# A change to a kernel

A Trainium2 kernel in Tile. Each change is traced through the code before it is run; then its result is given, and at the end why.

## The inputs

From the reference program:

~~~python
D_MODEL = 1024
BATCH = 1
SEQ = 1024
DEPTH = 2
DEC_BATCH = 8
DEC_SEQ = 16
PAST_LEN = 128
CHUNK = 64
EPS = 1e-6
A_WIDTH = 256
A_GROUPS = 4
A_GDIM = A_WIDTH // A_GROUPS
A_CHUNK = 128
B_WIDTH = 256
B_KW = 31
C_HEADS = 8
C_NOPE = 64
C_ROPE = 32
C_VDIM = 64
C_QRANK = 256
C_KVRANK = 128
C_WIDTH = C_HEADS * C_VDIM
ROPE_THETA = 10000.0
Q_BLOCK = 128
MEM_LEN = 256
MEM_HEADS = 4
MEM_HDIM = 128
MEM_WIDTH = MEM_HEADS * MEM_HDIM
D_FF = 4 * D_MODEL
IN_WIDTH = 2 * A_WIDTH + 2 * B_WIDTH + C_QRANK + C_KVRANK + C_ROPE
MIX_WIDTH = A_WIDTH + B_WIDTH + C_WIDTH
kernel_name = 'hybrid_streaming_encoder_step'
~~~

The reference program's inputs, by name, type and shape:

~~~text
x_prompt: float32 [1, 1024, 1024]
x_sample: float32 [8, 16, 1024]
mem_prompt: float32 [1, 256, 1024]
cache_mla_latent: float32 [2, 8, 128, 128]
cache_mla_krope: float32 [2, 8, 128, 32]
cache_conv: float32 [2, 8, 30, 256]
cache_mem_k: float32 [2, 8, 256, 4, 128]
cache_mem_v: float32 [2, 8, 256, 4, 128]
norm_mix_g: float32 [2, 1024]
w_in: float32 [2, 1024, 1440]
a_norm_g: float32 [2, 256]
a_ws: float32 [2, 4, 128, 128]
a_bs: float32 [2, 4, 128]
b_dw_w: float32 [2, 31, 256]
b_dw_b: float32 [2, 256]
b_ln_g: float32 [2, 256]
b_ln_b: float32 [2, 256]
c_qa_g: float32 [2, 256]
c_w_uq: float32 [2, 256, 768]
c_kva_g: float32 [2, 128]
c_w_ukv: float32 [2, 128, 1024]
c_qn_g: float32 [2, 64]
c_qr_g: float32 [2, 32]
c_kn_g: float32 [2, 64]
c_kr_g: float32 [2, 32]
w_out: float32 [2, 1024, 1024]
norm_mem_g: float32 [2, 1024]
mem_norm_g: float32 [2, 1024]
w_mq: float32 [2, 1024, 512]
w_mk: float32 [2, 1024, 512]
w_mv: float32 [2, 1024, 512]
w_mo: float32 [2, 512, 1024]
m_q_g: float32 [2, 128]
m_k_g: float32 [2, 128]
norm_ffn_g: float32 [2, 1024]
w_ff1: float32 [2, 1024, 4096]
w_ff2: float32 [2, 4096, 1024]
~~~

## The kernel

This version passes the check below. Parts that the changes do not touch are left out, as marked.

~~~python
import bisect
import heapq
import math
from contextlib import contextmanager
import numpy as np
import concourse.bass as bass
import concourse.tile as tile
from concourse import bacc, mybir
from concourse.bass_utils import run_bass_kernel_spmd
F32 = mybir.dt.float32
F32R = mybir.dt.float32r
AF = mybir.ActivationFunctionType
ALU = mybir.AluOpType
AX = mybir.AxisListType
EPS = 1e-6
NEG = -1e30
L = 2
D = 1024
T = 1152
CW = 384
NCH = 3
N_G, N_S = 6, 1
GROUPS = 3
CO = (2, 0, 1)
NT = 9
NPR = 4
DFF = 4096
NB = DFF // 256
W_F = 21000
W_R = 36048
KEEP = 6144
BIAS = 400.0
RAW_F = 4096
W_RAW = 2048
W_T = 1664
C_NMIX, C_NMEM, C_NFFN, C_MEMN, C_LNG, C_QG, C_KG = 0, 8, 16, 24, 32, 34, 35
C_QA, C_TAP, C_CB, C_LNB, C_MQG = 36, 38, 100, 102, 104
NCOL = 105
B_AN, B_KVA, B_QR, B_QRS, B_KR, B_KRS, B_MK = 0, 256, 384, 416, 448, 480, 512
B_BS = 640
NBC = 896
K_ID, K_M1024, K_M256, K_NH, K_NE, K_EPS, K_SM, K_CM = 0, 128, 256, 384, 400, 406, 407, 431
NK = 433
K_TRIL, K_COS, K_SIN = 433, 561, 849
# ... lines 45 to 51 left out
    half = 16
# ... lines 53 to 71 left out
class Buf:
    def __init__(self, arena, lo, n):
        self.arena, self.lo, self.n = arena, lo, n
        self.ap = arena.ap[:, lo:lo + n]
    def v(self, *dims):
        names = "abcdef"[:len(dims)]
        n = 1
        for d in dims:
            n *= d
        return self.ap[:, 0:n].rearrange("p (" + " ".join(names) + ") -> p " + " ".join(names), **dict(zip(names, dims)))
    def free(self):
        self.arena.release(self)
class Halves:
    def __init__(self, bh, bl):
        self.bufs, self.h, self.l, self.done = (bh, bl), bh.ap, bl.ap, 0.0
    def free(self):
        for b in self.bufs:
            b.free()
class Rows:
    def __init__(self, bufs, n):
        self.bufs, self.n = bufs, n
    def h(self, k, s=slice(None)):
        return self.bufs[k].ap[:, 0:self.n][:, s]
    def l(self, k, s=slice(None)):
        return self.bufs[k].ap[:, self.n:2 * self.n][:, s]
    def free(self):
        for b in self.bufs:
            b.free()
class Arena:
    def __init__(self, enc, ap, lo, hi, name):
        self.enc, self.ap, self.name = enc, ap, name
        self.segs = [(lo, hi, 0.0)]
        self.used, self.peak = 0, 0
    def find(self, n, end=0):
        now = self.enc.now()
        best = None
        i, segs = 0, self.segs
        while i < len(segs):
            j = i
            while j + 1 < len(segs) and segs[j + 1][0] == segs[j][1]:
                j += 1
            lo, hi = segs[i][0], segs[j][1]
            if hi - lo >= n:
                starts = {lo, hi - n}
                for s in segs[i:j + 1]:
                    if s[0] + n <= hi:
                        starts.add(s[0])
                    if s[1] - n >= lo:
                        starts.add(s[1] - n)
                for a in sorted(starts):
                    t = max(s[2] for s in segs[i:j + 1] if s[0] < a + n and s[1] > a)
                    left = min(a - lo, hi - a - n)
                    key = (-a,) if end > 0 else (a,) if end < 0 else (max(t - now, 0.0), left > 0, hi - lo, left, a)
                    if best is None or key < best[0]:
                        best = (key, a, t)
            i = j + 1
        return best
    def fits(self, n):
        run, end = 0, None
        for a, b, _ in self.segs:
            run = run + (b - a) if a == end else b - a
            end = b
            if run >= n:
                return True
        return False
    def left(self):
        return sum(b - a for a, b, _ in self.segs)
    def alloc(self, n, end=0):
        best = self.find(n, end)
        if best is None:
            raise MemoryError(f"{self.name}: {n} words wanted, used {self.used}, free {self.segs}")
        _, lo, t = best
        out = []
        for a, b, s in self.segs:
            if a < lo:
                out.append((a, min(b, lo), s))
            if b > lo + n:
                out.append((max(a, lo + n), b, s))
        self.segs = sorted(x for x in set(out) if x[1] > x[0])
        self.used += n
        self.peak = max(self.peak, self.used)
        b = Buf(self, lo, n)
        b.t = t
        self.enc.after(t)
        return b
    def release(self, buf):
        self.used -= buf.n
        self.segs = sorted(self.segs + [(buf.lo, buf.lo + buf.n, self.enc.last())])
class Thread:
    def __init__(self, gen, prio, tc, seq, name):
        self.gen, self.prio, self.tc, self.pe, self.seq, self.name, self.cond = gen, prio, tc, 0.0, seq, name, None
SPECIAL = {AF.Exp: "L", AF.Ln: "L", AF.Gelu: "G", AF.Tanh: "G"}
SETS = {"L": "natural_log_exp_and_others", "G": "gelu_and_others"}
class Enc:
    def __init__(self, tc, io, psg, pss, arena_f, arena_r, dram):
        self.tc, self.nc, self.io = tc, tc.nc, io
        self.psg, self.pss = psg, pss
        self.e = {"PE": 0.0, "DMA": 0.0}
        self.busy = {"ACT": [], "DVE": [], "POOL": []}
        self.threads, self.events, self.seq = [], {}, 0
        self.cur = Thread(None, 0, 0.0, 0, "start")
        self.gfree, self.sfree = [0.0] * N_G, [0.0] * N_S
        self.F = Arena(self, arena_f, 0, W_F, "F")
        self.AR = Arena(self, arena_r, 0, W_R, "R")
        self.table, self.table_ins, self.table_ops = None, None, []
        self.yscr, self.xscr, self.kvscr = dram
    def now(self):
        return max(self.e["PE"], self.cur.tc)
    def last(self):
        return max(self.cur.tc, self.cur.pe)
    def after(self, t):
        self.cur.tc = max(self.cur.tc, t)
    def gap(self, eng, t, cost):
        b = self.busy[eng]
        i = bisect.bisect_right(b, (t, math.inf))
        if i and b[i - 1][1] > t:
            t = b[i - 1][1]
        while i < len(b) and b[i][0] < t + cost:
            t = max(t, b[i][1])
            i += 1
        return t, i
    def op(self, eng, cost, lat=90.0):
        th = self.cur
        if eng == "PE":
            fin = max(self.e["PE"], th.tc) + cost
            self.e["PE"] = fin
            th.pe = fin + 170.0
        elif eng == "DMA":
            fin = max(self.e[eng], th.tc, th.pe) + cost
            self.e[eng] = fin
            th.tc = fin + lat
        else:
            t, i = self.gap(eng, max(th.tc, th.pe), cost)
            b = self.busy[eng]
            b.insert(i, (t, t + cost))
            if len(b) > 400:
                del b[:200]
            th.tc = t + cost + lat
    @contextmanager
    def fork(self):
        th = self.cur
        tc, pe = th.tc, th.pe
        yield
        th.side = max(th.tc, th.pe)
        th.tc, th.pe = tc, pe
    def spawn(self, gen, prio, name, tc=None):
        self.seq += 1
        t = Thread(gen, prio, self.last() if tc is None else tc, self.seq, name)
        self.threads.append(t)
        return t
    def plan(self):
        while self.threads:
            run = [t for t in self.threads if t.cond is None or t.cond()]
            if not run:
                raise RuntimeError("stuck: " + ", ".join(t.name for t in self.threads)
                                   + f" F {self.F.used} {self.F.segs} R {self.AR.used} {self.AR.segs}")
            now = self.e["PE"]
            ready = [t for t in run if t.tc <= now]
            th = min(ready, key=lambda t: (t.prio, t.seq)) if ready else min(run, key=lambda t: (t.tc, t.prio, t.seq))
            self.cur, th.cond = th, None
            try:
                th.cond = next(th.gen)
            except StopIteration:
                self.threads.remove(th)
    def set(self, *name, t=None):
        self.events[name] = self.last() if t is None else t
    def wait(self, *name):
        while name not in self.events:
            yield lambda: name in self.events
        if self.events[name] > self.cur.tc:
            self.after(self.events[name])
            yield
    def A(self, arena, n, end=0, keep=None):
        ok = lambda: arena.fits(n) and (keep is None or arena.left() - n >= keep())
        while not ok():
            yield ok
        b = arena.alloc(n, end)
        if b.t > self.e["PE"]:
            yield
        return b
    def rows(self, arena, k):
        bs = []
        for _ in range(k):
            b = yield from self.A(arena, 2 * CW, 1)
            bs.append(b)
        return Rows(bs, CW)
    def pair(self, n, end=0, keep=None):
        bh = yield from self.A(self.AR, n, end, None if keep is None else lambda: keep() + n)
        bl = yield from self.A(self.AR, n, end)
        return Halves(bh, bl)
    def _slot(self, free):
        if self.cur.tc > self.e["PE"]:
            yield
        while not free:
            yield lambda: bool(free)
        t = heapq.heappop(free)
        if t > self.cur.tc:
            self.after(t)
            yield
    def G(self):
        yield from self._slot(self.gfree)
        return self.psg.tile([128, 512], F32, name="g", tag="g")
    def S(self):
        yield from self._slot(self.sfree)
        return self.pss.tile([128, 1024], F32, name="s", tag="s")
    def RG(self):
        heapq.heappush(self.gfree, self.last())
    def RS(self):
        heapq.heappush(self.sfree, self.last())
    @staticmethod
    def n(ap):
        n = 1
        for d in ap.shape[1:]:
            n *= d
        return n
    @staticmethod
    def psum(ap):
        return ap.tensor.space == bass.MemoryType.PSUM if hasattr(ap.tensor, "space") else False
    def act(self, out, in_, func, bias=None, scale=None, accum_out=None):
        kw = {}
        c = self.n(in_) / 1.2 + 90.0
        for k, x in (("bias", bias), ("scale", scale)):
            if x is not None:
                kw[k] = x
                c += 0.0 if isinstance(x, float) else 60.0
        if accum_out is not None:
            kw["accum_out"] = accum_out
            c += 93.0
        kind = SPECIAL.get(func)
        if kind and kind != self.table:
            p = self.nc.scalar.preload_act_table_set(SETS[kind])
            for o in self.table_ops + ([self.table_ins] if self.table_ins else []):
                self._order(p, o)
            self.table, self.table_ins, self.table_ops = kind, p, []
            self.op("ACT", 1300.0)
        i = self.nc.scalar.activation(out, in_, func, **kw)
        if kind:
            self._order(i, self.table_ins)
            self.table_ops.append(i)
        self.op("ACT", c)
    def _order(self, a, b):
        self.tc.add_manual_dep(
            a.ins, b.ins.name,
            mybir.DependencyInfo(mybir.DependencyClass.NoSync, mybir.DependencyReason.DATA),
            reason="table order")
    def acopy(self, out, in_):
        self.nc.scalar.copy(out, in_)
        self.op("ACT", self.n(out) / 1.2 + 90.0)
    def vtt(self, out, a, b, op):
        self.nc.vector.tensor_tensor(out=out, in0=a, in1=b, op=op)
        self.op("DVE", self.n(out) / 0.96 + 66.0)
    def ptt(self, out, a, b, op):
        self.nc.gpsimd.tensor_tensor(out=out, in0=a, in1=b, op=op)
        n = self.n(out)
        self.op("POOL", n * 2.1 + 147.0 if op != ALU.pow else n * 165.0 + 298.0)
    def pick(self, cd, cp, bias=0.0):
        t = max(self.cur.tc, self.cur.pe)
        return self.gap("DVE", t, cd)[0] + cd + bias <= self.gap("POOL", t, cp)[0] + cp
    def tt(self, out, a, b, op, bias=0.0):
        n = self.n(out)
        (self.vtt if self.pick(n / 0.96 + 66, n * 2.1 + 147, bias) else self.ptt)(out, a, b, op)
    def scl(self, x, s):
        n = self.n(x)
        t = max(self.cur.tc, self.cur.pe)
        e = lambda eng, c: self.gap(eng, t, c)[0] + c
        ends = (e("ACT", n / 1.2 + 152), e("DVE", n / 1.92 + 130) + BIAS, e("POOL", n * 1.15 + 130) + 100)
        if ends[0] == min(ends):
            self.act(x, x, AF.Copy, scale=s)
        elif ends[1] == min(ends):
            self.vts(x, x, s, None, ALU.mult)
        else:
            self.pts(x, x, s, 0.0, ALU.mult, ALU.add)
    def vts(self, out, a, s1, s2, o0, o1=None, fast=True):
        kw = dict(op0=o0)
        if o1 is not None:
            kw["op1"] = o1
        self.nc.vector.tensor_scalar(out, a, s1, s2, **kw)
        self.op("DVE", self.n(out) / (1.92 if fast else 0.96) + (66.0 if isinstance(s1, float) else 128.0))
    def pts(self, out, a, s1, s2, o0, o1):
        self.nc.gpsimd.tensor_scalar(out, a, s1, s2, op0=o0, op1=o1)
        self.op("POOL", self.n(out) * 1.15 + 130.0)
    def ts(self, out, a, s1, s2, o0, o1):
        n = self.n(out)
        (self.vts if self.pick(n / 1.92 + 66, n * 1.15 + 130) else self.pts)(out, a, s1, s2, o0, o1)
    def stt(self, out, a, s, b, o0, o1):
        self.nc.vector.scalar_tensor_tensor(out, a, s, b, op0=o0, op1=o1)
        self.op("DVE", self.n(out) / 0.96 + (66.0 if isinstance(s, float) else 128.0))
    def red(self, out, in_, op, **kw):
        self.nc.vector.tensor_reduce(out, in_, axis=AX.X, op=op, **kw)
        self.op("DVE", self.n(in_) / 0.96 + 66.0)
    def recip(self, x):
        self.nc.vector.reciprocal(x, x)
        self.op("DVE", 70.0 + 8.0 * self.n(x))
    def vset(self, ap, val):
        self.nc.vector.memset(ap, val)
        self.op("DVE", 75.0)
    def pset(self, ap, val):
        self.nc.gpsimd.memset(ap, val)
        self.op("POOL", self.n(ap) * 0.6 + 80.0)
    def dma(self, out, in_):
        self.nc.sync.dma_start(out, in_)
        n = self.n(out) * out.shape[0] * 4
        self.op("DMA", 60.0 + n / 220.0, 1900.0)
    def dma_r(self, out, in_):
        self.dma(out.bitcast(F32), in_.bitcast(F32))
    def mm(self, out, a, b, start, stop, rate=1.0, **kw):
        self.nc.tensor.matmul(out, a, b, start=start, stop=stop, **kw)
        n = self.n(b)
        if a.dtype == F32R:
            c = n * 0.4236 if n > 128 else 213.0
        else:
            c = 4 * max(n, 54) * 0.4236
        self.op("PE", c * rate)
    def mm3(self, out, ah, al, bh, bl, start, stop):
        self.mm(out, ah, bh, start, False)
        self.mm(out, ah, bl, False, False)
        self.mm(out, al, bh, False, stop)
    def tr(self, out, in_):
        self.nc.tensor.transpose(out, in_, self.ident)
        self.op("PE", 109.0)
    def split(self, h, l, src, ps=False):
        n = self.n(src)
        t = max(self.cur.tc, self.cur.pe)
        ca, cd = n / 1.2 + 90, n / (0.96 if ps else 1.92) + 66
        if self.gap("ACT", t, ca)[0] + ca <= self.gap("DVE", t, cd)[0] + cd:
            self.acopy(h, src)
        else:
            self.nc.vector.tensor_copy(h, src)
            self.op("DVE", n / (0.96 if ps else 1.92) + 66.0)
        (self.vtt if ps else self.tt)(l, src, h.bitcast(F32), ALU.subtract)
    def split_scaled(self, h, l, src, g):
        self.act(h, src, AF.Copy, scale=g)
        self.stt(l, src, g, h.bitcast(F32), ALU.mult, ALU.subtract)
    def tmp(self, n):
        return self.TF.alloc(n)
    def sm(self, n):
        if self.smp + n > self.SM.n:
            self.smp = 0
        a = self.SM.ap[:, self.smp:self.smp + n]
        self.smp += n
        return a
    def col(self, l, c):
        return self.cols.ap[:, l * NCOL + c:l * NCOL + c + 1]
    def w_jobs(self):
        io, j = self.io, []
        mkv = lambda l: [((n, l), io[n][l, i], 1024, None) for n in ("mk", "mv") for i in range(4)]
        for l in range(L):
            for i in range(4):
                j.append((("fm", l), io["wfm"][l, i], 1024, None))
            if l == 0:
                for i in range(L):
                    j += mkv(i)
            for i in range(4):
                j.append((("y", l), io["wy"][l, i], 832, None))
            for i in range(4, 6):
                j.append((("fm", l), io["wfm"][l, i], 1024, None))
            for i in range(2):
                j.append((("x", l), io["wx"][l, i], 1024, None))
            for i in range(NPR):
                j.append((("qk", l), io["wqk"][l, i], 640, None))
            for i in range(8):
                j.append((("wo", l), io["wo"][l, i], 1024, ("qkv", l, 3)))
            for i in range(4):
                j.append((("mq", l), io["mq"][l, i], 1024, None))
            for i in range(4):
                j.append((("mo", l), io["mo"][l, i], 1024, ("mq1", l)))
            for b in range(NB + 1):
                if b < NB:
                    for i in range(2):
                        j.append((("w1", l), io["w1"][l, 2 * b + i], 1024, None))
                if b > 0:
                    for i in range(2):
                        j.append((("w2", l), io["w2"][l, 2 * (b - 1) + i], 1024, None))
        return j
    def raw(self, n):
        ok = lambda: self.RAW.fits(n) or self.F.fits(RAW_F)
        while not ok():
            yield ok
        t = [a.find(m)[2] if a.fits(m) else math.inf for a, m in ((self.RAW, n), (self.F, RAW_F))]
        return (self.RAW if t[0] <= max(t[1], self.e["DMA"]) else self.F).alloc(n)
    def loader(self):
        for i, (name, src, n, gate) in enumerate(self.w_jobs()):
            if gate:
                yield from self.wait(*gate)
            while self.w_out >= self.w_lim:
                yield lambda: self.w_out < self.w_lim
            b = yield from self.pair(n, -1, lambda: self.keep)
            if i:
                raw = yield from self.raw(n)
                self.dma(raw.ap, src)
            else:
                raw = self.w_first
                self.after(raw.done)
            self.loads += 1
            yield
            self.split(b.h, b.l, raw.ap)
            raw.free()
            b.done = self.cur.tc
            self.wq.setdefault(name, []).append(b)
            self.w_out += 1
            self.cur.tc = max(self.e["DMA"] - 4000.0, 0.0)
            yield
    def W(self, *name):
        while not self.wq.get(name):
            yield lambda: bool(self.wq.get(name))
        b = self.wq[name].pop(0)
        self.w_out -= 1
        if b.done > self.cur.tc:
            self.after(b.done)
            yield
        return b
    def ssq(self, acc, x, first):
        if first:
            self.act(acc.ap, x, AF.Square)
        else:
            t = self.tmp(acc.n)
            self.act(t.ap, x, AF.Square)
            self.tt(acc.ap, acc.ap, t.ap, ALU.add)
            t.free()
    def rstd(self, r, ms):
        a = self.tmp(self.n(ms))
        self.act(r, ms, AF.Ln, bias=self.eps)
        self.act(r, r, AF.Exp, scale=-0.5)
        self.act(a.ap, r, AF.Square)
        self.stt(a.ap, ms, EPS, a.ap, ALU.add, ALU.mult)
        self.stt(r, a.ap, 3.0, r, ALU.subtract, ALU.mult)
        a.free()
    def small_rstd(self, ss, ne):
        self.ptt(ss, ss, ne, ALU.add)
        self.ptt(ss, ss, self.nhalf[:, 0:self.n(ss)], ALU.pow)
    def pow_rstd(self, ss, scale):
        n = self.n(ss)
        self.pts(ss, ss, scale, EPS, ALU.mult, ALU.add)
        self.ptt(ss, ss, self.nhalf[:, 0:n], ALU.pow)
# ... lines 506 to 544 left out
    def use(self, *name):
        while name not in self.events:
            yield lambda: name in self.events
        return self.events[name]
    def start(self):
        nc, io, F = self.nc, self.io, self.F
        self.cols, self.bcb = F.alloc(NCOL * L), F.alloc(NBC)
        self.kc = F.alloc(NK)
        k = self.kc.ap
        self.ident = k[:, K_ID:K_ID + 128]
        self.m1024 = k[:, K_M1024:K_M1024 + 128]
        self.m256 = k[:, K_M256:K_M256 + 128]
        self.nhalf = k[:, K_NH:K_NH + 16]
        self.ne = k[:, K_NE:K_NE + 6]
        self.eps = k[:, K_EPS:K_EPS + 1]
        self.tabs = F.alloc(576)
        tf = F.alloc(W_T)
        self.TF = Arena(self, F.ap, tf.lo, tf.lo + tf.n, "T")
        raw = F.alloc(W_RAW)
        self.RAW = Arena(self, F.ap, raw.lo, raw.lo + raw.n, "RAW")
        self.SM, self.smp = F.alloc(256), 0
        self.w_lim = 6
        self.wq, self.w_out, self.keep, self.loads = {}, 0, 9216, 0
        self.acc, self.xn, self.r, self.rt = {}, [None] * NCH, [None] * NCH, [None] * NCH
        self.rts = F.alloc(3 * NCH).ap
        self.XF = [None] * NCH
        gains = [self.cols.ap[:, l * NCOL:(l + 1) * NCOL] for l in range(L)]
        self.ahead(gains[0], io["cols"][0])
        self.fetch_x(0, (0, 1))
        self.w_first = self.RAW.alloc(1024)
        self.w_first.done = self.ahead(self.w_first.ap, io["wfm"][0, 0])
        self.fetch_x(0, (2, 3))
        self.ahead(k, io["kc"][:, 0:NK])
        self.ahead(gains[1], io["cols"][1])
        for g in gains:
            cl = lambda a, b, r=slice(None): g[r, a:b]
            for c, f in ((cl(0, C_NMEM), -0.5), (cl(C_NMEM, C_NFFN), 0.5), (cl(C_NFFN, C_QG), -0.5),
                         (cl(C_QG, C_KG, slice(0, 64)), math.sqrt(64.0 / 96.0)),
                         (cl(C_QG, C_KG, slice(64, 96)), math.sqrt(32.0 / 96.0)),
                         (cl(C_KG, C_QA, slice(0, 64)), 8.0)):
                with self.fork():
                    self.after(3000.0 if g is gains[0] else 14000.0)
                    self.vts(c, c, f, None, ALU.mult)
        self.spawn(self.first_x(), 0, "first_x", 0.0)
        self.spawn(self.loader(), 0, "loader", 0.0)
        self.spawn(self.dense(), 8, "dense", 0.0)
        self.plan()
    def ahead(self, out, in_):
        with self.fork():
            self.cur.tc = self.cur.pe = 0.0
            self.dma(out, in_)
        return self.cur.side
    def fetch_x(self, c, parts):
        if self.XF[c] is None:
            self.XF[c] = self.F.alloc(3072)
        for p in parts:
            k = 2 * p
            t = self.ahead(self.XF[c].ap[:, k * CW:(k + 2) * CW], self.io["x"][c, :, k * CW:(k + 2) * CW])
            self.set("x", c, k, t=t)
            self.set("x", c, k + 1, t=t)
    def first_x(self):
        for c in range(NCH):
            if c:
                while self.loads < 4:
                    yield lambda: self.loads >= 4
                self.fetch_x(c, range(4))
            x = self.XF[c].v(8, CW)
            a = self.F.alloc(CW)
            self.acc[(0, C_NMIX, c)] = a
            for k in range(8):
                yield from self.wait("x", c, k)
                self.ssq(a, x[:, k], k == 0)
            self.set("acc", 0, C_NMIX, c)
        mem = yield from self.A(self.F, 2048)
        t = self.ahead(mem.ap, self.io["mem"])
        self.spawn(self.mem_kv(mem), 9, "mem_kv", t)
    def mem_kv(self, mem):
        io, F = self.io, self.F
# ... lines 623 to 641 left out
        self.cur.tc = t0
# ... lines 643 to 700 left out
        self.keep = 6 * T
        self.w_lim = 4
# ... lines 703 to 738 left out
    def dense(self):
        for c in range(NCH):
            self.spawn(self.norm(0, c, C_NMIX, "drop"), 1, f"norm{c}")
        for l in range(L):
            self.l = l
            yield from self.mixer_in(l)
            yield from self.mixer_out(l)
            yield from self.cross(l)
            yield from self.ffn(l)
    def prod(self, ps, n, w, rhs, nk):
        for k in range(nk):
            ks = slice(k * 128, k * 128 + 128)
            h, lo = rhs(k)
            self.mm3(ps[:, 0:n], w.h[:, ks], w.l[:, ks], h, lo, k == 0, k == nk - 1)
            if k % 3 == 2:
                yield
    def fm(self, w, c):
        ps = yield from self.G()
        d = self.xn[c]
        yield from self.prod(ps, CW, w, lambda k: (d.h(k), d.l(k)), 8)
        return ps
    def mixer_in(self, l):
        nc, io, F, AR = self.nc, self.io, self.F, self.AR
        z = []
        ws = []
        for _ in range(4):
# ... lines 765 to 809 left out
        for _ in range(2):
            b = yield from self.pair(T, 1)
            self.cq.append(b)
        self.lat = yield from self.pair(T, 1)
# ... lines 814 to 817 left out
        for _ in range(4):
# ... lines 819 to 871 left out
        self.keep = KEEP
# ... lines 873 to 914 left out
        cq, lat = self.cq, self.lat
        cs = slice(c * CW, (c + 1) * CW)
        done = 0.0
# ... lines 918 to 951 left out
    def tables(self, l):
        v3 = lambda a: a.rearrange("p (t d) -> p t d", t=NT)
        cs = self.F.alloc(576)
        self.dma(cs.ap, self.io["kc"][:, K_COS:K_SIN + 288])
        cos, sin = v3(cs.ap[:, 0:288]), v3(cs.ap[:, 288:576])
        bc = lambda c: self.bcb.ap[:, c:c + 32].unsqueeze(1).broadcast_to([128, NT, 32])
        self.cgq, self.sgq = v3(self.tabs.ap[:, 0:288]), v3(self.tabs.ap[:, 288:576])
        self.tabk = self.F.alloc(576)
        for o, a, b in ((self.cgq, cos, B_QR), (self.sgq, sin, B_QRS),
                        (v3(self.tabk.ap[:, 0:288]), cos, B_KR), (v3(self.tabk.ap[:, 288:576]), sin, B_KRS)):
            self.ptt(o, a, bc(b), ALU.mult)
        cs.free()
# ... lines 964 to 998 left out
    def conv(self, l, z):
        F = self.F
# ... lines 1001 to 1044 left out
        done = self.last()
# ... lines 1046 to 1063 left out
    def attention(self, l):
        F, AR = self.F, self.AR
# ... lines 1066 to 1070 left out
        cq, lat, krv = self.cq, self.lat, self.kr.v(NT, 32)
        self.f_keep = 4096
        for pr in range(NPR):
# ... lines 1074 to 1077 left out
            V = yield from self.pair(1024, 1)
# ... lines 1079 to 1084 left out
            for t in range(NT):
                yield from self.wait("lat", l, t // 3)
                ts = slice(t * 128, t * 128 + 128)
                tb = yield from self.A(F, 384, 0, lambda: self.f_keep)
# ... lines 1089 to 1128 left out
    def heads(self, l):
        AR, F = self.AR, self.F
        self.qk, self.qks, self.qk_live = {}, {}, 0
# ... lines 1132 to 1171 left out
    def units(self, l):
        self.vleft = {}
        yield from self.wait("lat", l, 2)
        self.groups, self.vq = 0, []
        for h in range(2 * NPR):
# ... lines 1177 to 1183 left out
            for p in (0, 3, 1, 2):
# ... lines 1185 to 1188 left out
                for qi in range(2):
                    i = 2 * p + qi
                    w = 128 * (i + 1)
                    P = yield from self.A(self.F, 256 * (p + 1))
                    S = yield from (self.S() if p >= 2 else self.G())
# ... lines 1194 to 1202 left out
                    P = P.ap
# ... lines 1204 to 1219 left out
    def values(self, l, h, p, Ps):
        AR, pr = self.AR, h // 2
        V, _ = self.V[pr]
        t8 = lambda a: a.rearrange("p (t n) -> p t n", t=8)
        Vh, Vl = t8(V.h), t8(V.l)
        pts = []
        self.vq.append((h, p))
        for jb in range(p + 1):
            b = yield from self.pair(512, 0, lambda: 0 if self.vq[0] == (h, p) else 4096)
            ps = yield from self.G()
            for jj in range(2):
                for qi in range(2):
                    j = 2 * jb + jj
                    self.tr(ps[:, jj * 256 + qi * 128:jj * 256 + qi * 128 + 128], Ps[qi].ap[:, j * 128:j * 128 + 128])
            with self.fork():
                self.split(b.h, b.l, ps, True)
                self.RG()
            b.done = self.cur.side
            pts.append(b)
            yield
        for b in Ps:
            b.free()
        self.groups -= 1
        ps = yield from self.G()
        nj = 2 * p + 2
        for jb in range(p + 1):
            b = pts[jb]
            self.after(b.done)
            yield
            for j in (2 * jb, 2 * jb + 1):
                o = (j % 2) * 256
                self.mm3(ps[:, 0:256], Vh[:, j], Vl[:, j], b.h[:, o:o + 256], b.l[:, o:o + 256], j == 0, j == nj - 1)
            b.free()
        r = slice((h % 2) * 64, (h % 2) * 64 + 64)
        y = self.yc[pr]
        cs = slice(p * 256, p * 256 + 256)
        self.split(y.h[r, cs], y.l[r, cs], ps[r, 0:256], True)
        self.RG()
        self.vq.remove((h, p))
        self.vleft[pr] -= 1
        if not self.vleft[pr]:
            V.free()
            self.set("yc", l, pr)
    def sample(self, l):
        io, F, AR = self.io, self.F, self.AR
# ... lines 1265 to 1270 left out
        raw = rb.ap
# ... lines 1272 to 1278 left out
        for pr in range(NPR):
# ... lines 1280 to 1329 left out
            for hh in range(2):
                S = yield from self.G()
# ... lines 1332 to 1337 left out
                P = yield from self.A(F, 384)
# ... lines 1339 to 1383 left out
    def fill_ring(self, l):
        AR = self.AR
        for pr in range(2):
            yield from self.wait("yc", l, pr)
            yield from self.wait("ys", l, pr)
            y = self.yc[pr]
            for c in range(NCH):
                cs = slice(c * CW, (c + 1) * CW)
                self.dma_r(self.yscr[c, :, 4 + pr, 0], y.h[:, cs])
                self.dma_r(self.yscr[c, :, 4 + pr, 1], y.l[:, cs])
            self.yc[pr].free()
            yield
        self.ring = {}
        for c in CO:
            for ct in range(2):
                yield from self.wait("ya", l, c, ct)
                yield from self.wait("yb", l, c, ct)
            yield from self.wait("qkv", l, 3)
            bs = []
            for i in range(6):
                b = yield from self.A(AR, 2 * CW, 1, lambda: self.keep)
                self.dma_r(b.v(2, CW), self.yscr[c, :, i])
                bs.append(b)
            self.ring[c] = Rows(bs, CW)
            self.set("ring", l, c)
            yield
            b = yield from self.A(self.F, 3072)
            self.XF[c] = b
            self.dma(b.ap, self.io["x"][c] if l == 0 else self.xscr[c])
            self.set("xf", l, c)
            yield
    def mixer_out(self, l):
        def rhs(c):
            def f(k):
                if k < 6:
                    return self.ring[c].h(k), self.ring[c].l(k)
                d = self.yc[k - 4]
                return d.h[:, c * CW:(c + 1) * CW], d.l[:, c * CW:(c + 1) * CW]
            return f
        for pr in range(NPR):
            yield from self.wait("yc", l, pr)
            yield from self.wait("ys", l, pr)
        self.keep = 0
        for m0 in range(0, 8, 4):
            ws = []
            for _ in range(4):
                w = yield from self.W("wo", l)
                ws.append(w)
            for c in CO:
                if m0 == 0:
                    yield from self.wait("ring", l, c)
                    yield from self.wait("xf", l, c)
                for mi in range(4):
                    ps = yield from self.G()
                    yield from self.prod(ps, CW, ws[mi], rhs(c), 8)
                    self.residual(l, c, m0 + mi, ps, C_NMEM)
                    if c == CO[-1]:
                        ws[mi].free()
                if m0 == 4:
                    self.ring[c].free()
                    self.spawn(self.norm(l, c, C_NMEM, None), 1, f"norm{c}")
        self.yc[2].free()
        self.yc[3].free()
    def residual(self, l, c, m, ps, stat=None, lnorm=None):
        x = self.XF[c].v(8, CW)
        with self.fork():
            self.vtt(x[:, m], x[:, m], ps[:, 0:CW], ALU.add)
            self.RG()
            if stat is not None:
                ln = l if lnorm is None else lnorm
                if m == 0:
                    self.acc[(ln, stat, c)] = self.F.alloc(CW)
                self.ssq(self.acc[(ln, stat, c)], x[:, m], m == 0)
                if m == 7:
                    self.set("acc", ln, stat, c)
    def cross(self, l):
        io, F, AR = self.io, self.F, self.AR
        self.om = {}
        self.mkv = []
        for _ in range(8):
# ... lines 1464 to 1471 left out
        wq = []
        for _ in range(4):
            w = yield from self.W("mq", l)
            wq.append(w)
        self.keep = 9216
        self.cross_left, self.cross_busy = NCH, 0
        for i, c in enumerate(CO):
# ... lines 1479 to 1495 left out
            if i == 1:
                self.set("mq1", l)
            self.spawn(self.cross_chunk(l, c), 3, "cross_chunk")
        for w in wq:
            w.free()
        ws = []
        for _ in range(4):
            w = yield from self.W("mo", l)
            ws.append(w)
        self.keep = 18432 + 9216
        for c in range(NCH):
            yield from self.wait("om", l, c)
            o = self.om[c]
            for m in range(8):
                w = ws[m // 2]
                ps = yield from self.G()
# ... lines 1512 to 1528 left out
        done = self.cur.tc
# ... lines 1530 to 1549 left out
    def cross_chunk(self, l, c):
        F, AR = self.F, self.AR
# ... lines 1552 to 1557 left out
        for pr in range(2):
            while self.cross_busy == 2:
                yield lambda: self.cross_busy < 2
            if c != CO[0]:
                yield from self.wait("mq", l, c, nt - 1)
            self.cross_busy += 1
            if pr == 0:
# ... lines 1565 to 1569 left out
            for tt in range(nt):
                yield from self.wait("mq", l, c, tt)
                qb, r = self.mqs[(c, tt)]
                q = qb.v(2, 4, 128)
                S = yield from self.G()
# ... lines 1575 to 1578 left out
                P = yield from self.A(F, 512)
# ... lines 1580 to 1647 left out
    def cache(self):
        while not self.mc:
            yield lambda: bool(self.mc)
        b = self.mc.pop(0)
        self.after(b.done)
        yield
        return b
    def cross_sample(self, l, q, r):
        io, F = self.io, self.F
# ... lines 1657 to 1659 left out
        for h in range(4):
            S = yield from self.G()
# ... lines 1662 to 1669 left out
            P = yield from self.A(F, 512)
# ... lines 1671 to 1705 left out
        while 2 not in self.om:
# ... lines 1707 to 1713 left out
        yield from self.wait("om2", l)
        self.set("om", l, 2)
    def ffn(self, l):
        F, AR = self.F, self.AR
        last = NB - 1
        hid, w2 = {}, {}
        for c in range(NCH):
            yield from self.wait("xn", l, C_NFFN, c)
        hb6 = []
        for _ in range(2 * NCH):
            b = yield from self.rows(AR, 2)
            hb6.append(b)
        self.keep = 0
        def up(b):
            for m in range(2):
                w = yield from self.W("w1", l)
                for c in range(NCH):
                    if m == 0:
                        hid[(b, c)] = hb6.pop(0)
                    hb = hid[(b, c)]
                    ps = yield from self.fm(w, c)
                    t = self.tmp(CW)
                    rs = yield from self.use("r", l, C_NFFN, c)
                    with self.fork():
                        self.after(rs)
                        self.stt(t.ap, ps[:, 0:CW], 0.0, self.r[c].ap, ALU.min, ALU.mult)
                        self.RG()
                        self.act(t.ap, t.ap, AF.Square)
                        self.split(hb.h(m), hb.l(m), t.ap)
                        hb.t = self.last()
                        t.free()
                    if b == last and m == 1:
                        self.xn[c].free()
                        self.r[c].free()
                w.free()
        def get2(b):
            w2[b] = []
            for _ in range(2):
                w = yield from self.W("w2", l)
                w2[b].append(w)
# ... lines 1754 to 1786 left out
        if l + 1 < L:
            self.keep = 18432 + 6 * T
        for c in range(NCH):
            yield from down(last - 1, c)
            yield from down(last, c)
        for b in (last - 1, last):
            for w in w2[b]:
                w.free()
    def run(self):
        self.mqs = {}
        self.start()
OUTS = dict(
    o_y=(NCH, 128, 8 * CW), o_lat=(L, NT, 128, 128), o_kr=(L, 128, 288), o_cp=(L, 128, 2, 30), o_cs=(L, 128, 2, 8, 30),
    o_mk=(L, 2, 128, 512), o_mv=(L, 2, 128, 512), o_gv=(L, 128, 256))
def _lay_out(a):
    f = lambda n: np.asarray(a[n])
    o = {}
    X = np.concatenate([f("x_prompt")[0], f("x_sample").reshape(128, D)], 0)
    o["x"] = X.reshape(NCH, CW, 8, 128).transpose(0, 3, 2, 1).reshape(NCH, 128, 8 * CW)
    o["mem"] = f("mem_prompt")[0].reshape(256, 8, 128).transpose(2, 1, 0).reshape(128, 2048)
    o["kc"] = _constants()
# ... lines 1808 to 1827 left out
    mo = kt(f("w_mo"), 128)
# ... lines 1829 to 1840 left out
    bs = np.repeat(f("a_bs").reshape(L, 2, 2, 1, 128), 64, 3).reshape(L, 2, 128, 128).transpose(0, 2, 1, 3).reshape(L, 128, 256)
# ... lines 1842 to 1848 left out
def body(tc, io):
    with tc.tile_pool(name="mem", bufs=1) as mem, \
            tc.tile_pool(name="psg", bufs=N_G, space=bass.MemoryType.PSUM) as psg, \
            tc.tile_pool(name="pss", bufs=N_S, space=bass.MemoryType.PSUM) as pss, \
            tc.tile_pool(name="scr", bufs=1, space=bass.MemoryType.DRAM) as dr:
        af = mem.tile([128, W_F], F32, name="arena_f")
        ar = mem.tile([128, W_R], F32R, name="arena_r")
        yscr = dr.tile([NCH, 128, 6, 2, CW], F32R, name="yscr")
        xscr = dr.tile([NCH, 128, 8 * CW], F32, name="xscr")
        kvscr = dr.tile([L, 4, 128, 1024], F32R, name="kvscr")
# ... lines 1859 to 1861 left out
def kernel(**inputs):
    arrays = _lay_out(inputs)
    nc = bacc.Bacc("TRN2", target_bir_lowering=False, num_devices=1, dynamic_dma_scratch_size=1024)
    io = {k: nc.dram_tensor(k, v.shape, mybir.dt.from_np(v.dtype), kind="ExternalInput").ap() for k, v in arrays.items()}
    for k, s in OUTS.items():
        io[k] = nc.dram_tensor(k, s, F32, kind="ExternalOutput").ap()
# ... lines 1868 to 1873 left out
    lat = np.asarray(r["o_lat"])
# ... lines 1875 to 1884 left out
~~~

## The check

Each version is built for the chip and then run in the instruction-level simulator with its race detector on. The run must end, and the outputs must be finite and agree with the reference within bounds. A version can fail by a data race, a semaphore race, a deadlock, NaN or inf, wrong values, a read of memory that it has not written, or a refusal by the build. The simulator fills memory that was never written with NaN and refuses most reads of bytes that still belong to an earlier tile. Tile gives a tile its slot at its first write; tiles of one tag take their slots in the order in which the code first writes them, while other ready work may be reordered; a deadlock over slots is found when the kernel is built.

## Change 1, to the kernel above

~~~diff
--- before.py
+++ after.py
@@ -31,6 +31,7 @@
 KEEP = 6144
 BIAS = 400.0
 RAW_F = 4096
+RAW_N = 2
 W_RAW = 2048
 W_T = 1664
 C_NMIX, C_NMEM, C_NFFN, C_MEMN, C_LNG, C_QG, C_KG = 0, 8, 16, 24, 32, 34, 35
@@ -88,12 +89,16 @@
         for b in self.bufs:
             b.free()
 class Rows:
-    def __init__(self, bufs, n):
-        self.bufs, self.n = bufs, n
+    def __init__(self, bufs, n, k):
+        self.bufs, self.n, self.per = bufs, n, len(bufs) // k
+    def part(self, k, half, s):
+        b = self.bufs[k * self.per + half * (self.per - 1)].ap
+        o = half * self.n * (2 - self.per)
+        return b[:, o:o + self.n][:, s]
     def h(self, k, s=slice(None)):
-        return self.bufs[k].ap[:, 0:self.n][:, s]
+        return self.part(k, 0, s)
     def l(self, k, s=slice(None)):
-        return self.bufs[k].ap[:, self.n:2 * self.n][:, s]
+        return self.part(k, 1, s)
     def free(self):
         for b in self.bufs:
             b.free()
@@ -157,6 +162,14 @@
     def release(self, buf):
         self.used -= buf.n
         self.segs = sorted(self.segs + [(buf.lo, buf.lo + buf.n, self.enc.last())])
+def span(ap, dims):
+    t = ap.tensor
+    off, size = ap.offset, sum((n - 1) * abs(s) for s, n in dims) + 1
+    if dims[0][0] == math.prod(list(t.shape)[1:]):
+        s, n = dims[0]
+        size -= (n - 1) * s
+        return t.name, off // s, off // s + n, off % s, off % s + size
+    return t.name, 0, 128, off, off + size
 class Thread:
     def __init__(self, gen, prio, tc, seq, name):
         self.gen, self.prio, self.tc, self.pe, self.seq, self.name, self.cond = gen, prio, tc, 0.0, seq, name, None
@@ -167,13 +180,14 @@
         self.tc, self.nc, self.io = tc, tc.nc, io
         self.psg, self.pss = psg, pss
         self.e = {"PE": 0.0, "DMA": 0.0}
-        self.busy = {"ACT": [], "DVE": [], "POOL": []}
+        self.busy = {"ACT": [], "DVE": [], "POOL": [], "DMA": []}
         self.threads, self.events, self.seq = [], {}, 0
         self.cur = Thread(None, 0, 0.0, 0, "start")
         self.gfree, self.sfree = [0.0] * N_G, [0.0] * N_S
         self.F = Arena(self, arena_f, 0, W_F, "F")
         self.AR = Arena(self, arena_r, 0, W_R, "R")
-        self.table, self.table_ins, self.table_ops = None, None, []
+        self.table, self.table_ins, self.table_ops, self.table_in, self.table_t = None, None, [], 0.0, 0.0
+        self.trace, self.manual = [], []
         self.yscr, self.xscr, self.kvscr = dram
     def now(self):
         return max(self.e["PE"], self.cur.tc)
@@ -193,20 +207,71 @@
     def op(self, eng, cost, lat=90.0):
         th = self.cur
         if eng == "PE":
-            fin = max(self.e["PE"], th.tc) + cost
-            self.e["PE"] = fin
-            th.pe = fin + 170.0
-        elif eng == "DMA":
-            fin = max(self.e[eng], th.tc, th.pe) + cost
-            self.e[eng] = fin
-            th.tc = fin + lat
+            t = max(self.e["PE"], th.tc)
+            self.e["PE"] = t + cost
+            th.pe = t + cost + 170.0
+            self.log(t)
         else:
             t, i = self.gap(eng, max(th.tc, th.pe), cost)
+            if eng == "DMA":
+                self.e[eng] = max(self.e[eng], t + cost)
             b = self.busy[eng]
             b.insert(i, (t, t + cost))
             if len(b) > 400:
                 del b[:200]
             th.tc = t + cost + lat
+            self.log(t)
+    def log(self, t):
+        self.trace.append((t, self.nc.cur_bb.bb.instructions[-1]))
+    def fix_order(self):
+        n = len(self.trace)
+        index = {ins.name: i for i, (_, ins) in enumerate(self.trace)}
+        preds = [set() for _ in range(n)]
+        for a, b in self.manual:
+            preds[index[a]].add(index[b])
+        seen = {}
+        for i, (_, ins) in enumerate(self.trace):
+            new = []
+            for write, aps in ((False, ins.ins), (True, ins.outs)):
+                for x in aps:
+                    ap = getattr(x, "bass_ap", None)
+                    if ap is not None and not isinstance(ap.tensor, bass.DRamTensorHandle):
+                        new.append((write,) + span(ap, x.ap))
+            for write, name, p0, p1, lo, hi in new:
+                cells = seen.setdefault(name, {})
+                for c in range(lo // 128, (hi + 127) // 128):
+                    keep = []
+                    for e in cells.get(c, ()):
+                        j, w, q0, q1, a, b = e
+                        hit = a < hi and lo < b and q0 < p1 and p0 < q1
+                        if hit and (w or write) and j != i:
+                            preds[i].add(j)
+                        a, b = max(a, c * 128), min(b, c * 128 + 128)
+                        if not (write and j != i and lo <= a and b <= hi and p0 <= q0 and q1 <= p1):
+                            keep.append(e)
+                    keep.append((i, write, p0, p1, lo, hi))
+                    cells[c] = keep
+        succ, left = [[] for _ in range(n)], [len(p) for p in preds]
+        for i, p in enumerate(preds):
+            for j in p:
+                succ[j].append(i)
+        heap = [(t, i) for i, (t, _) in enumerate(self.trace) if not left[i]]
+        heapq.heapify(heap)
+        prev = {}
+        while heap:
+            _, i = heapq.heappop(heap)
+            ins = self.trace[i][1]
+            if ins.engine in prev:
+                self._after(ins, prev[ins.engine])
+            prev[ins.engine] = ins
+            for j in succ[i]:
+                left[j] -= 1
+                if not left[j]:
+                    heapq.heappush(heap, (self.trace[j][0], j))
+    def _after(self, a, b):
+        self.tc.add_manual_dep(
+            a, b.name, mybir.DependencyInfo(mybir.DependencyClass.NoSync, mybir.DependencyReason.DATA),
+            reason="planned order")
     @contextmanager
     def fork(self):
         th = self.cur
@@ -249,12 +314,12 @@
         if b.t > self.e["PE"]:
             yield
         return b
-    def rows(self, arena, k):
+    def rows(self, arena, k, per=1):
         bs = []
-        for _ in range(k):
-            b = yield from self.A(arena, 2 * CW, 1)
+        for _ in range(k * per):
+            b = yield from self.A(arena, 2 * CW // per, 1)
             bs.append(b)
-        return Rows(bs, CW)
+        return Rows(bs, CW, k)
     def pair(self, n, end=0, keep=None):
         bh = yield from self.A(self.AR, n, end, None if keep is None else lambda: keep() + n)
         bl = yield from self.A(self.AR, n, end)
@@ -303,13 +368,19 @@
             for o in self.table_ops + ([self.table_ins] if self.table_ins else []):
                 self._order(p, o)
             self.table, self.table_ins, self.table_ops = kind, p, []
+            self.after(self.table_t)
             self.op("ACT", 1300.0)
+            self.table_in = self.table_t = self.cur.tc
         i = self.nc.scalar.activation(out, in_, func, **kw)
         if kind:
+            self.after(self.table_in)
             self._order(i, self.table_ins)
             self.table_ops.append(i)
         self.op("ACT", c)
+        if kind:
+            self.table_t = max(self.table_t, self.cur.tc)
     def _order(self, a, b):
+        self.manual.append((a.ins.name, b.ins.name))
         self.tc.add_manual_dep(
             a.ins, b.ins.name,
             mybir.DependencyInfo(mybir.DependencyClass.NoSync, mybir.DependencyReason.DATA),
@@ -443,34 +514,47 @@
                     for i in range(2):
                         j.append((("w2", l), io["w2"][l, 2 * (b - 1) + i], 1024, None))
         return j
-    def raw(self, n):
-        ok = lambda: self.RAW.fits(n) or self.F.fits(RAW_F)
+    def raw(self, n, more):
+        spare = lambda: more and self.raw_f < RAW_N and self.F.fits(RAW_F)
+        ok = lambda: self.RAW.fits(n) or spare()
         while not ok():
             yield ok
-        t = [a.find(m)[2] if a.fits(m) else math.inf for a, m in ((self.RAW, n), (self.F, RAW_F))]
-        return (self.RAW if t[0] <= max(t[1], self.e["DMA"]) else self.F).alloc(n)
+        t = [self.RAW.find(n)[2] if self.RAW.fits(n) else math.inf, self.F.find(RAW_F)[2] if spare() else math.inf]
+        a = self.RAW if t[0] <= max(t[1], self.e["DMA"]) else self.F
+        b = a.alloc(n)
+        self.raw_f += a is self.F
+        return b
+    def fetch(self):
+        for i, (name, src, n, gate) in enumerate(self.w_jobs()):
+            if i:
+                raw = yield from self.raw(n, name[0] not in ("qk", "wo", "mq", "mo"))
+                self.dma(raw.ap, src)
+                raw.done = self.cur.tc
+            else:
+                raw = self.w_first
+            self.raws.append((name, n, gate, raw))
+            self.loads += 1
+            self.cur.tc = max(self.e["DMA"] - 4000.0, 0.0)
+            yield
     def loader(self):
-        for i, (name, src, n, gate) in enumerate(self.w_jobs()):
+        for _ in self.w_jobs():
+            while not self.raws:
+                yield lambda: bool(self.raws)
+            name, n, gate, raw = self.raws.pop(0)
             if gate:
                 yield from self.wait(*gate)
             while self.w_out >= self.w_lim:
                 yield lambda: self.w_out < self.w_lim
-            b = yield from self.pair(n, -1, lambda: self.keep)
-            if i:
-                raw = yield from self.raw(n)
-                self.dma(raw.ap, src)
-            else:
-                raw = self.w_first
-                self.after(raw.done)
-            self.loads += 1
+            self.cur.tc = 0.0
+            b = yield from self.pair(n, -1, lambda: max(self.keep, self.ring_left))
+            self.after(raw.done)
             yield
             self.split(b.h, b.l, raw.ap)
             raw.free()
+            self.raw_f -= raw.arena is self.F
             b.done = self.cur.tc
             self.wq.setdefault(name, []).append(b)
             self.w_out += 1
-            self.cur.tc = max(self.e["DMA"] - 4000.0, 0.0)
-            yield
     def W(self, *name):
         while not self.wq.get(name):
             yield lambda: bool(self.wq.get(name))
@@ -563,8 +647,8 @@
         raw = F.alloc(W_RAW)
         self.RAW = Arena(self, F.ap, raw.lo, raw.lo + raw.n, "RAW")
         self.SM, self.smp = F.alloc(256), 0
-        self.w_lim = 6
-        self.wq, self.w_out, self.keep, self.loads = {}, 0, 9216, 0
+        self.w_lim, self.raws, self.raw_f = 6, [], 0
+        self.wq, self.w_out, self.keep, self.ring_left, self.loads = {}, 0, 9216, 0, 0
         self.acc, self.xn, self.r, self.rt = {}, [None] * NCH, [None] * NCH, [None] * NCH
         self.rts = F.alloc(3 * NCH).ap
         self.XF = [None] * NCH
@@ -586,6 +670,7 @@
                     self.after(3000.0 if g is gains[0] else 14000.0)
                     self.vts(c, c, f, None, ALU.mult)
         self.spawn(self.first_x(), 0, "first_x", 0.0)
+        self.spawn(self.fetch(), 0, "fetch", 0.0)
         self.spawn(self.loader(), 0, "loader", 0.0)
         self.spawn(self.dense(), 8, "dense", 0.0)
         self.plan()
@@ -1393,7 +1478,7 @@
                 self.dma_r(self.yscr[c, :, 4 + pr, 1], y.l[:, cs])
             self.yc[pr].free()
             yield
-        self.ring = {}
+        self.ring, self.rung = {}, 0
         for c in CO:
             for ct in range(2):
                 yield from self.wait("ya", l, c, ct)
@@ -1402,9 +1487,12 @@
             bs = []
             for i in range(6):
                 b = yield from self.A(AR, 2 * CW, 1, lambda: self.keep)
+                if self.ring_left:
+                    self.ring_left -= 2 * CW
                 self.dma_r(b.v(2, CW), self.yscr[c, :, i])
                 bs.append(b)
-            self.ring[c] = Rows(bs, CW)
+            self.ring[c] = Rows(bs, CW, 6)
+            self.rung += 1
             self.set("ring", l, c)
             yield
             b = yield from self.A(self.F, 3072)
@@ -1424,6 +1512,7 @@
             yield from self.wait("yc", l, pr)
             yield from self.wait("ys", l, pr)
         self.keep = 0
+        self.ring_left = (NCH - self.rung) * 12 * CW + 2048
         for m0 in range(0, 8, 4):
             ws = []
             for _ in range(4):
@@ -1432,6 +1521,8 @@
             for c in CO:
                 if m0 == 0:
                     yield from self.wait("ring", l, c)
+                    if c == CO[-1]:
+                        self.ring_left = 0
                     yield from self.wait("xf", l, c)
                 for mi in range(4):
                     ps = yield from self.G()
@@ -1502,7 +1593,7 @@
         for _ in range(4):
             w = yield from self.W("mo", l)
             ws.append(w)
-        self.keep = 18432 + 9216
+        self.keep = 18432 + 9216 + 1024
         for c in range(NCH):
             yield from self.wait("om", l, c)
             o = self.om[c]
@@ -1720,15 +1811,15 @@
         for c in range(NCH):
             yield from self.wait("xn", l, C_NFFN, c)
         hb6 = []
-        for _ in range(2 * NCH):
-            b = yield from self.rows(AR, 2)
-            hb6.append(b)
-        self.keep = 0
         def up(b):
             for m in range(2):
                 w = yield from self.W("w1", l)
                 for c in range(NCH):
                     if m == 0:
+                        if b < 2:
+                            r = yield from self.rows(AR, 2, 2)
+                            self.keep -= 2 * 2 * CW + (1024 if (b, c) == (1, 2) else 0)
+                            hb6.append(r)
                         hid[(b, c)] = hb6.pop(0)
                     hb = hid[(b, c)]
                     ps = yield from self.fm(w, c)
@@ -1795,6 +1886,7 @@
     def run(self):
         self.mqs = {}
         self.start()
+        self.fix_order()
 OUTS = dict(
     o_y=(NCH, 128, 8 * CW), o_lat=(L, NT, 128, 128), o_kr=(L, 128, 288), o_cp=(L, 128, 2, 30), o_cs=(L, 128, 2, 8, 30),
     o_mk=(L, 2, 128, 512), o_mv=(L, 2, 128, 512), o_gv=(L, 128, 256))
~~~

### Trace

1. The hunks in order.
- `RAW_N = 2` is new.
- `Rows` takes `k` and can hold two buffers per row.
- `span` turns an operand into partition and free bounds.
- `busy` gains a DMA list, and `e["DMA"]` becomes a maximum.
- `op` logs every instruction with its planned start. `fix_order` chains each engine by NoSync edges.
- `rows` gains `per`.
- `act` carries table times, and `_order` records pairs.
- The loader is divided into `fetch` (raw DMA) and `loader` (split), joined by `self.raws`.
- `ring_left` and `rung` reserve R words for the ring.
- The keep in `cross` grows by 1024.
- `ffn` allocates hidden rows lazily and lowers `keep`.
- `run` calls `fix_order`.

2. `Rows` indexing. The ring passes 6 buffers with k = 6, so `per` = 1. `l(k)` uses buffer k at offset 1*384*(2-1) = 384, as before. In `ffn`, `rows(AR, 2, 2)` takes four buffers of 2*384//2 = 384 words. `h(0)`, `l(0)`, `h(1)`, `l(1)` read buffers 0, 1, 2, 3 at offset half*384*0 = 0. Each slice is 384 wide inside 384 words. The default `per=1` keeps other callers of `rows` valid. `split(hb.h(m), hb.l(m), t.ap)` writes both halves under those names. No uninitialised bytes arise here.

3. First trips of `fetch` and `loader`. Job 0 takes `w_first` from RAW with `done` set by `ahead`. Job 1 takes the other 1024 words of RAW. Jobs 2 and 3 may go to F, with `raw_f` reaching 2. The loader pops job 0, makes the pair, splits and frees. Its `raw_f -= raw.arena is self.F` subtracts False, so the counter stays right. An F buffer subtracts 1. `first_x` waits for `loads >= 4`, and `fetch` raises it whenever raw space returns. `raws` is FIFO, and one loader takes jobs in `w_jobs` order, so names match weights.

4. Could a gated job hold staging for ever? "wo" waits on `("qkv", l, 3)` and "mo" on `("mq1", l)`. Both carry `more` False, so they use RAW only, at most two blocks. The gates are set by other threads. Neither gate needs a later weight: the qk weights precede wo, and mq precedes mo. F buffers hold at most 2*1024 = 2048 words, each taken only if a 4096 run is free. Whether the unseen F user of `norm` fits beside two of them cannot be formed from printed lines.

5. Ring reservation. With `rung` = 0, `ring_left` = 3*12*384+2048 = 15872. Each of 18 blocks takes off 768, or 13824, leaving 2048. `mixer_out` asks for four wo pairs (8192 words) before it waits on the ring. At the end `yc[2]` and `yc[3]` hold 4*1152 = 4608, leaving 31440. Ring 13824 and weights 8192 leave 9424. The loader test, left minus 2048 at least 2048, holds. `ring_left = 0` comes after the last ring wait and before the second half's weights are needed. If blocks were already placed before it is set, the unfinished chunk is only overcounted, by at most 6*768 = 4608 words. The space above absorbs that.

6. Hidden rows. `keep` is set to 18432+9216+1024 = 28672. The six lazy allocations subtract 1536 each, 9216 in all, and 1024 at (1, 2). That leaves 18432 unless something else lowers it. Three xn take 3*6144 = 18432 of 36048, so left is 17616. With `keep` at 28672 no w1 pair could pass, and `up(0)` would wait on `W("w1", l)`. Is there another decrement?

7. The printed passing code bears on this. At the end of layer 0 it sets `keep = 18432 + 6 * T` = 25344, and layer 1 needs fm weights before the printed `keep = KEEP`. With xn of layer 1 allocated, left is at most 17616, which is below 25344. The passing version needs the 18432 lowered in lines left out (`norm` or `mixer_in`), most naturally as each xn is allocated. If `norm` does this, `ffn` begins at 10240 and ends at exactly 0. The lines are left out, so this closes only by inference. On that reading the first w1 pairs see 17616-2048 = 15568, then 13520 and 11472, all at least 10240. Three load before rows are taken, and each row then releases its reservation.

8. `fix_order` dependencies. Every pred index j is below i: `seen` is filled in trace order, and a table edge points from a new instruction to an older one. The heap therefore empties without a cycle among these. A covered entry is dropped only when the covering write already has it as pred, so order passes transitively. Cells of 128 words clip only the coverage test, while overlap uses full bounds. A stepped operand widens to its bounding range, which only adds edges.

9. DRAM is skipped by `not isinstance(ap.tensor, bass.DRamTensorHandle)`. Could the sync chain put a read of `yscr` before its write, against Tile's own edge? `fill_ring` writes rows 4 and 5 in its own thread with `tc` rising, and waits on "ya" and "yb", which carry times. A DMA in a gap starts at or after `th.tc`, so the reader's t exceeds the writer's. The `xscr` read in layer 1 comes after the layer-1 waits, far past layer 0's writes. The `kvscr` lines are left out.

10. PSUM slots. PE times use `max(self.e["PE"], th.tc)`, so they rise in code order. `RG` pushes the end time of the reader, and `_slot` applies `self.after(t)`, so a seventh tile's write is planned after some reader finished. Sorted by time, at most six "g" tiles are live. A pred planned later than its user could disturb this, for example the `sm` ring of 256 words, which wraps without a time. It would have to delay a PSUM reader behind work on a newer tile. Short scalars make that unlikely, and their users are mostly left out.

11. Activation tables. A switch does `self.after(self.table_t)`, later special calls do `self.after(self.table_in)`, and edges go both ways around the load. The Trainium skill's page on ScalarE activation LUTs warns that a function missing from the active set gives wrong values without a fault. Here no Exp can slip past a Gelu load.

12. Logging takes `nc.cur_bb.bb.instructions[-1]` straight after each emitting call. In `act` the preload is logged before the activation is emitted, so `index[a]` finds both names. NoSync edges remove none of Tile's synchronisation, so races and values are untouched.

13. Weighing. No fault is certain from printed lines. A failure would most likely be a stall: the `keep` balance of step 6, or the planned engine order against slot order in step 10. The riskiest new access is the raw DMA running ahead of its split. It is closed by `raw.free()` following `self.split(b.h, b.l, raw.ap)`, with Tile ordering the arena's bytes. A pass is forecast, with deadlock as the alternative.

Verdict before the run: it passes the check (chance of passing: 70 in 100).

### Result

The version passed the check.

## Why change 1 passed

A near version deadlocked:

~~~text
DeadlockException: Deadlock detected!
  line 1902, in kernel: with tile.TileContext(nc) as tc:
~~~

From that version to this one (the hunks that bear on the fault; 7 others are left out):

~~~diff
--- before.py
+++ after.py
@@ -163,4 +163,12 @@
         self.used -= buf.n
         self.segs = sorted(self.segs + [(buf.lo, buf.lo + buf.n, self.enc.last())])
+def span(ap, dims):
+    t = ap.tensor
+    off, size = ap.offset, sum((n - 1) * abs(s) for s, n in dims) + 1
+    if dims[0][0] == math.prod(list(t.shape)[1:]):
+        s, n = dims[0]
+        size -= (n - 1) * s
+        return t.name, off // s, off // s + n, off % s, off % s + size
+    return t.name, 0, 128, off, off + size
 class Thread:
     def __init__(self, gen, prio, tc, seq, name):
@@ -179,6 +187,6 @@
         self.F = Arena(self, arena_f, 0, W_F, "F")
         self.AR = Arena(self, arena_r, 0, W_R, "R")
-        self.table, self.table_ins, self.table_ops = None, None, []
-        self.queues = {}
+        self.table, self.table_ins, self.table_ops, self.table_in, self.table_t = None, None, [], 0.0, 0.0
+        self.trace, self.manual = [], []
         self.yscr, self.xscr, self.kvscr = dram
     def now(self):
@@ -203,11 +211,9 @@
             self.e["PE"] = t + cost
             th.pe = t + cost + 170.0
-            self.queue(eng, t)
-        elif eng == "DMA":
-            fin = max(self.e[eng], th.tc, th.pe) + cost
-            self.e[eng] = fin
-            th.tc = fin + lat
+            self.log(t)
         else:
             t, i = self.gap(eng, max(th.tc, th.pe), cost)
+            if eng == "DMA":
+                self.e[eng] = max(self.e[eng], t + cost)
             b = self.busy[eng]
             b.insert(i, (t, t + cost))
@@ -215,12 +221,52 @@
                 del b[:200]
             th.tc = t + cost + lat
-            self.queue(eng, t)
-    def queue(self, eng, t):
-        self.queues.setdefault(eng, []).append((t, len(self.queues.get(eng, ())), self.nc.cur_bb.bb.instructions[-1]))
+            self.log(t)
+    def log(self, t):
+        self.trace.append((t, self.nc.cur_bb.bb.instructions[-1]))
     def fix_order(self):
-        for q in self.queues.values():
-            q.sort(key=lambda x: x[:2])
-            for (_, _, a), (_, _, b) in zip(q, q[1:]):
-                self._after(b, a)
+        n = len(self.trace)
+        index = {ins.name: i for i, (_, ins) in enumerate(self.trace)}
+        preds = [set() for _ in range(n)]
+        for a, b in self.manual:
+            preds[index[a]].add(index[b])
+        seen = {}
+        for i, (_, ins) in enumerate(self.trace):
+            new = []
+            for write, aps in ((False, ins.ins), (True, ins.outs)):
+                for x in aps:
+                    ap = getattr(x, "bass_ap", None)
+                    if ap is not None and not isinstance(ap.tensor, bass.DRamTensorHandle):
+                        new.append((write,) + span(ap, x.ap))
+            for write, name, p0, p1, lo, hi in new:
+                cells = seen.setdefault(name, {})
+                for c in range(lo // 128, (hi + 127) // 128):
+                    keep = []
+                    for e in cells.get(c, ()):
+                        j, w, q0, q1, a, b = e
+                        hit = a < hi and lo < b and q0 < p1 and p0 < q1
+                        if hit and (w or write) and j != i:
+                            preds[i].add(j)
+                        a, b = max(a, c * 128), min(b, c * 128 + 128)
+                        if not (write and j != i and lo <= a and b <= hi and p0 <= q0 and q1 <= p1):
+                            keep.append(e)
+                    keep.append((i, write, p0, p1, lo, hi))
+                    cells[c] = keep
+        succ, left = [[] for _ in range(n)], [len(p) for p in preds]
+        for i, p in enumerate(preds):
+            for j in p:
+                succ[j].append(i)
+        heap = [(t, i) for i, (t, _) in enumerate(self.trace) if not left[i]]
+        heapq.heapify(heap)
+        prev = {}
+        while heap:
+            _, i = heapq.heappop(heap)
+            ins = self.trace[i][1]
+            if ins.engine in prev:
+                self._after(ins, prev[ins.engine])
+            prev[ins.engine] = ins
+            for j in succ[i]:
+                left[j] -= 1
+                if not left[j]:
+                    heapq.heappush(heap, (self.trace[j][0], j))
     def _after(self, a, b):
         self.tc.add_manual_dep(
@@ -323,11 +369,17 @@
                 self._order(p, o)
             self.table, self.table_ins, self.table_ops = kind, p, []
+            self.after(self.table_t)
             self.op("ACT", 1300.0)
+            self.table_in = self.table_t = self.cur.tc
         i = self.nc.scalar.activation(out, in_, func, **kw)
         if kind:
+            self.after(self.table_in)
             self._order(i, self.table_ins)
             self.table_ops.append(i)
         self.op("ACT", c)
+        if kind:
+            self.table_t = max(self.table_t, self.cur.tc)
     def _order(self, a, b):
+        self.manual.append((a.ins.name, b.ins.name))
         self.tc.add_manual_dep(
             a.ins, b.ins.name,
~~~

The weak point is the per-engine chain that `fix_order` adds. Tile already orders instructions by data and by `_order`. A chain edge against those orders closes a cycle, which Tile finds while building.

The near version sorted each compute queue by planned start, `q.sort(key=lambda x: x[:2])`, and chained neighbours. `gap` lets a thread take an earlier idle stretch. Its `act` had no `self.after(self.table_t)`, so a table load could be planned before special calls that `_order(p, o)` puts ahead of it. Shared bytes whose reuse carries no time, such as the wrapping `sm` ring, allow the same. Its message, `DeadlockException: Deadlock detected!` at the `TileContext` line, names no pair. The table load is the likely one, not run singly. A shortage of arena words would instead raise `RuntimeError("stuck: ...")` in `plan` or `MemoryError` in `alloc`, so the `ring_left` lines likely do not explain it.

This version gathers `preds` from on-chip overlaps and from `self.manual`, and releases an instruction only under `if not left[i]` or `if not left[j]`. All chains come from one topological order, so they cannot oppose those edges. `self.after(self.table_t)` and `self.after(self.table_in)` keep table times consistent too. The deciding rule is from the code: the chains must agree with the dependencies.

The trace in hindsight. The forecast was right. Step 8 decided it: preds have lower indices, so the heap empties in one order that respects them. Step 11 adds the table times. Recounted: 15872 - 13824 = 2048, 28672 - 10240 = 18432, and 11472 stands above 10240.

Step 9 is incomplete: it compares planned times, but the heap may hold a DRAM writer back for its preds while a later-planned reader is ready, and DRAM overlaps give no pred. Step 13 rightly lists the planned engine order among the likely stalls, but only against slot order; the near version points to the chain against data and table order. Its remark on the raw DMA concerns memory accesses only. The result settles the doubts on `keep`, slots and DRAM order for this build only. Step 5's `yc` sizes, step 7's balance, step 10's live-tile count and part of step 9 rested on left-out lines or inference.

To carry over. When a change chains instructions per engine by planned time, check that every chain comes from an order that also respects data overlaps and manual edges, including DRAM and slot reuse that the dependency scan skips.
